# A change to a kernel

A Trainium2 kernel in raw Bass. Each change is traced through the code before it is run; then its result is given, and at the end why.

## The inputs

From the reference program:

~~~python
D_MODEL = 1024
BATCH = 1
SEQ = 128
DEPTH = 1
DEC_BATCH = 1
DEC_SEQ = 512
PAST_LEN = 128
GRID_W = 64
Q_BLOCK = 128
RMS_EPS = 1e-6
ROPE_THETA = 10000.0
N_MOD = 6
H_A = 8
KV_A = 2
HD_A = 128
H_B = 8
Q_LORA = 256
KV_LORA = 128
NOPE_B = 128
ROPE_B = 64
VD_B = 128
N_EXPERTS = 64
TOP_K = 8
N_GROUPS = 8
TOPK_GROUPS = 4
D_EXPERT = 256
D_SHARED = 256
ROUTED_SCALE = 2.5
EXPERT_BLOCK = 128
IN_SIZES = (H_A * HD_A, KV_A * HD_A, KV_A * HD_A, Q_LORA, KV_LORA, ROPE_B, D_MODEL, D_MODEL)
D_IN = H_A * HD_A + 2 * KV_A * HD_A + Q_LORA + KV_LORA + ROPE_B + 2 * D_MODEL
kernel_name = 'hybrid_gqa_mla_moe_diffusion_step'
~~~

The reference program's inputs, by name, type and shape:

~~~text
x_prompt: float32 [1, 128, 1024]
x_sample: float32 [1, 512, 1024]
c: float32 [1, 1024]
cache_gqa_k: float32 [1, 1, 2, 128, 128]
cache_gqa_v: float32 [1, 1, 2, 128, 128]
cache_mla_ckv: float32 [1, 1, 128, 128]
cache_mla_krope: float32 [1, 1, 128, 64]
c_ctx: float32 [1024]
w_mod: float32 [1, 1024, 6144]
b_mod: float32 [1, 6144]
norm1_g: float32 [1, 1024]
norm2_g: float32 [1, 1024]
w_in: float32 [1, 1024, 4032]
gqa_qn: float32 [1, 128]
gqa_kn: float32 [1, 128]
mla_qa_g: float32 [1, 256]
mla_kva_g: float32 [1, 128]
w_qb: float32 [1, 256, 1536]
w_kvb: float32 [1, 128, 2048]
mla_qn_nope: float32 [1, 128]
mla_qn_rope: float32 [1, 64]
mla_kn_nope: float32 [1, 128]
mla_kn_rope: float32 [1, 64]
w_oa: float32 [1, 1024, 1024]
w_ob: float32 [1, 1024, 1024]
w_out: float32 [1, 1024, 1024]
w_router: float32 [1, 1024, 64]
router_bias: float32 [1, 64]
w_e1: float32 [1, 64, 1024, 256]
w_e3: float32 [1, 64, 1024, 256]
w_e2: float32 [1, 64, 256, 1024]
w_s1: float32 [1, 1024, 256]
w_s3: float32 [1, 1024, 256]
w_s2: float32 [1, 256, 1024]
~~~

## The kernel

This version passes the check below. Parts that the changes do not touch are left out, as marked.

~~~python
from contextlib import ExitStack
import numpy as np
import concourse.bass as bass
from concourse import mybir
F32 = mybir.dt.float32
F32R = mybir.dt.float32r
I32 = mybir.dt.int32
ALU = mybir.AluOpType
ACT = mybir.ActivationFunctionType
AX_X = mybir.AxisListType.X
AX_XY = mybir.AxisListType.XY
P = 128
D = 1024
SEQ, LAT, PAST = 128, 512, 128
TOK = SEQ + LAT
NT = TOK // P
KT = D // P
# ... lines 18 to 21 left out
HA, KVA, HD = 8, 2, 128
HB, QL, KVL, NOPE, ROPE, VD = 8, 256, 128, 128, 64, 128
KEYS = TOK + PAST
NK = KEYS // P
NE, TOPK, NG, TOPG = 64, 8, 8, 4
FE = 256
# ... lines 28 to 31 left out
RING = 4
# ... lines 33 to 42 left out
    def at(self, off, *shape, rows=P):
        n = int(np.prod(shape))
        t, base = (self.tensors[0], 0) if off < self.border else (self.tensors[1], self.border)
        v = t[0:rows, off - base:off - base + n]
        if len(shape) == 2:
            v = v.rearrange("p (a b) -> p a b", a=shape[0])
        if len(shape) == 3:
            v = v.rearrange("p (a b c) -> p a b c", a=shape[0], b=shape[1])
        return v
# ... lines 52 to 55 left out
def build(nc, I, O, S, ctx):
    def sb(name, shape, dt=F32):
        return ctx.enter_context(nc.sbuf_tensor(name, shape, dt))
    def sem(name):
        return ctx.enter_context(nc.semaphore(name))
    M_H, M_OA, M_OB, M_R, M_SC, M_TB = 0, 5120, 10240, 15360, 31744, 40320
    M_END = M_TB + 9728
    mem_at = -(-nc.sbuf_base // 32) * 32
    mem = Mem(sb("mem_h", [P, M_OA]), sb("mem", [P, M_END - M_OA]), M_OA)
# ... lines 65 to 68 left out
    cols = sb("cols", [P, 84])
    modc = sb("modc", [P, 16, 2])
    small = sb("small", [P, 128])
    nhalf = sb("nhalf", [P, 16])
    psum = ctx.enter_context(nc.psum_tensor("psum", [P, 4096], F32))
    def bank(b, n=1):
        return psum[:, b * 512:(b + n) * 512]
# ... lines 76 to 113 left out
    rows = mem.at(M_SC + 5120, 128, rows=84)
# ... lines 115 to 121 left out
    w_mod_v = I["w_mod"][0].rearrange("(k p) n -> p k n", p=P)
# ... lines 123 to 132 left out
    with nc.Block() as block:
        @block.sync
        def _(sp):
            def load_mod(c, half):
                k = half * KT // 2
                sp.dma_start(wmod[c][:, k:k + KT // 2, :], w_mod_v[:, k:k + KT // 2, c * 512:(c + 1) * 512])\
                  .then_inc(s_wm[2 * c + half], 16)
# ... lines 140 to 168 left out
        def _(pool):
            pool.memset(nhalf[:, :], -0.5).then_inc(s_p, 1)
            pool.memset(invlen[:, 0:2], 1.0 / HD).then_inc(s_p, 1)
            pool.memset(invlen[:, 2:3], 1.0 / QL).then_inc(s_p, 1)
            pool.memset(invlen[:, 3:4], 1.0 / KVL).then_inc(s_p, 1)
            pool.memset(invlen[:, 4:5], 1.0 / ROPE).then_inc(s_p, 1)
            pool.wait_ge(s_sqx, NT)
            pool.wait_ge(s_p, 5)
            pool.tensor_scalar(ss, ss, 1.0 / D, EPS, ALU.mult, ALU.add).then_inc(s_p, 1)
            pool.wait_ge(s_p, 6)
            pool.tensor_tensor(rstd, ss, nhalf[:, 0:NT], ALU.pow).then_inc(s_rstd, 1)
# ... lines 180 to 201 left out
        def _(dve):
# ... lines 203 to 220 left out
            for t in range(NT):
                y = min(t, 1)
                dve.wait_ge(s_xT, t + 1)
                for k in range(4):
                    ins = dve.tensor_scalar(hT[:, k, t * P:(t + 1) * P],
# ... lines 226 to 229 left out
        def _(pe):
# ... lines 231 to 234 left out
            for c in range(4):
                for k in range(KT):
                    if k % (KT // 2) == 0:
                        pe.wait_ge(s_wm[2 * c + min(k, 1)], 16)
                    mm = pe.matmul(bank(c)[0:2, :], cols[:, k:k + 9:8], wmod[c][:, k, :],
# ... lines 240 to 302 left out
    CHUNKS = (("q", 0, 512), ("kv", C_KA, 512), ("lat", C_CQ, 448), ("q", 512, 512))
    UNITS = [(c, t) for c in range(4) for t in range(NT)]
    GROUPS = {"q": 4, "kv": 2, "lat": 3}
    AHEAD = {1: (0, 3), 2: (3, 6), 3: (6, KT)}
    def project_mla(pe, h, t):
# ... lines 308 to 311 left out
        for k in range(2):
            mm = pe.matmul(pZ[:, 640 + t * ROPE:640 + (t + 1) * ROPE], cqT[:, k, t * P:(t + 1) * P],
# ... lines 314 to 321 left out
    with nc.Block() as block:
# ... lines 323 to 346 left out
        def _(pe):
            def project(i):
# ... lines 349 to 357 left out
                for k in range(KT):
                    if i == 0:
                        pe.wait_ge(s_wlP if k % 2 else s_wlV, k // 2 + 1)
                    xh, xl = hHi[:, k, t * P:(t + 1) * P], hLo[:, k, t * P:(t + 1) * P]
                    pe.matmul(out, xh, zHi[b][:, k, 0:w], start=(k == 0), stop=False)
                    pe.matmul(out, xl, zHi[b][:, k, 0:w], start=False, stop=False)
                    mm = pe.matmul(out, xh, zLo[b][:, k, 0:w], start=False, stop=(k == KT - 1))
                mm.then_inc(s_z, 1)
            def turn(i):
# ... lines 367 to 371 left out
                kind = CHUNKS[UNITS[i][0]][0]
# ... lines 373 to 391 left out
        def _(act):
# ... lines 393 to 399 left out
            def squares(i):
                c, t = UNITS[i]
                kind = CHUNKS[c][0]
# ... lines 403 to 415 left out
            def untangle(i):
                c, t = UNITS[i]
                kind = CHUNKS[c][0]
                act.wait_ge(s_zT, i + 1)
                ps = bank(4 + i % 2)
                if kind == "q":
                    h = 4 * (c // 3)
                    ins = act.activation(qT[:, h:h + 4, t * P:(t + 1) * P], ps.rearrange("p (h t) -> p h t", h=4),
                                         ACT.Copy)
                elif kind == "kv":
                    ins = take_keys(ps, key_col(t))
                else:
# ... lines 428 to 430 left out
                    ins = take_latent(ps, key_col(t))
# ... lines 432 to 454 left out
        def _(pool):
            def weights_lo(c, ks):
                w, b = CHUNKS[c][2], c % 2
                for k in ks:
                    pool.wait_ge(s_wh, KT * c + k + 1)
                    pool.tensor_tensor(zLo[b][:, k, 0:w], wz[b][:, k, 0:w], zHi[b][:, k, 0:w].bitcast(F32),
                                       ALU.subtract).then_inc(s_wlP, 1)
            weights_lo(0, range(1, KT, 2))
            for i, (c, t) in enumerate(UNITS):
                g = GROUPS[CHUNKS[c][0]]
                pool.wait_ge(s_zm, i + 1)
                pool.tensor_tensor(zrs[i % 2][:, 0:g], zss[i % 2][:, 0:g], nhalf[:, 0:g], ALU.pow).then_inc(s_zr, 1)
                if t in AHEAD and c < 3:
                    weights_lo(c + 1, range(*AHEAD[t]))
        @block.vector
        def _(dve):
# ... lines 471 to 482 left out
            def sums(i):
                c, t = UNITS[i]
                kind, g, ss, q = CHUNKS[c][0], GROUPS[CHUNKS[c][0]], zss[i % 2], zq[i % 2]
                dve.wait_ge(s_zq, i + 1)
                if kind == "lat":
                    for j, (a, w) in enumerate(((0, QL), (256, KVL), (384, ROPE))):
                        ins = dve.tensor_reduce(ss[:, j:j + 1], q[:, a:a + w], AX_X, ALU.add)
# ... lines 490 to 495 left out
            def apply(i):
                c, t = UNITS[i]
                kind, g, rs = CHUNKS[c][0], GROUPS[CHUNKS[c][0]], zrs[i % 2]
# ... lines 499 to 521 left out
                for a, b in ((0, h), (h, 0)):
                    ins = dve.tensor_tensor(r3[:, :, a:a + h], n3[:, :, b:b + h],
# ... lines 524 to 526 left out
            def lows(ps, col, keys, rope):
                if keys:
                    ins = dve.tensor_tensor(kLoA[:, :, col:col + P], ps[:, 0:256].rearrange("p (g t) -> p g t", g=KVA),
                                            kHiA[:, :, col:col + P].bitcast(F32), ALU.subtract)
                if rope:
                    ins = dve.tensor_tensor(krLo[:, col:col + P], ps[0:ROPE, 3 * P:4 * P],
# ... lines 533 to 550 left out
            for i in range(n):
# ... lines 552 to 556 left out
                if i == 2:
                    tables(CqB, CkB, CqB, gB, ROPE, SCALE_B)
                    tables(SqB, SkB, SqB, gB, ROPE, SCALE_B)
                    dve.sem_inc(s_gd, 1)
# ... lines 561 to 565 left out
    hz = mem.at(M_TB, 960)
    hq = mem.at(M_TB + 960, 1280)
    hr = mem.at(M_TB + 2240, 320)
    nmax = small[:, 48:53]
    rsum = small[:, 56:61]
    rinv = small[:, 64:69]
# ... lines 572 to 582 stand in the diff
    w_oa_v = I["w_oa"][0].rearrange("(k p) n -> p k n", p=P)
    w_ob_v = I["w_ob"][0].rearrange("(k p) n -> p k n", p=P)
    s_mwf = sem("s_mwf")
    def attend(kind, oT, q_of, k_of, v_of, at):
        mla = kind == "b"
        pr = [mem.at(at[b], 640) for b in range(2)]
        pT = mem.at(at[2], 5, LAT)
# ... lines 590 to 596 stand in the diff
        N = len(TILES)
        SB = 1 if mla else 2
        rT = [bank(7), pZ[:, 640:768]]
        def score_tile(n):
            b = 1 if mla else n % 2
            if TILES[n][1] == 0:
                return psum[:, 1024 * b:1024 * b + P]
            return psum[:, 1024 * b:1024 * (b + 1)].rearrange("p (a c) -> p a c", a=2)[:, :, 0:320]
# ... lines 605 to 610 left out
        with nc.Block() as block:
            if mla:
                @block.sync
                def _(sp):
# ... lines 615 to 636 stand in the diff
                    mm = project_mla(pe, h, t)
                    if t == NT - 1:
                        mm.then_inc(s["Z"], 1)
                def turn_q(h):
# ... lines 641 to 644 left out
                    if h:
                        pe.wait_ge(s["Ce"], h)
# ... lines 647 to 649 left out
                def scores(n):
                    h, t = TILES[n]
                    if t == 0 and mla:
                        pe.wait_ge(s["qe"], 3 * h + 3)
                        pe.wait_ge(s["ql"], 3 * h + 3)
                        pe.wait_ge(s["kl"], h + 1)
                    elif t == 0:
                        pe.wait_ge(s["ql"], h + 1)
# ... lines 658 to 662 left out
                    for a, (c, w) in enumerate([(0, P)] if t == 0 else [(P, 320), (P + 320, 320)]):
# ... lines 664 to 666 left out
                        mm = pe.matmul(o, qh[:, tok], kl[:, key], start=False, stop=not mla)
                        if mla:
                            pe.matmul(o, qs[:, tok], krHH[:, key], start=False, stop=False)
                            mm = pe.matmul(o, qs[0:ROPE, tok], krLo[:, key], start=False, stop=True)
                    mm.then_inc(s["S"], 1)
# ... lines 672 to 681 left out
                def values(n):
                    h, t = TILES[n]
                    v = v_of(h)
                    pe.wait_ge(s["TeV"], n + 1)
# ... lines 686 to 693 stand in the diff
                    if t == 1 and h:
                        pe.wait_ge(s["Oe"], h)
                    for j, kt in enumerate(KEY_TILES):
                        mm = pe.matmul(pO[:, (t - 1) * P:t * P], v[:, kt, :], pT[:, j, (t - 1) * P:t * P],
# ... lines 698 to 710 stand in the diff
                for n in range(N + 2):
                    if n < N:
                        h, t = TILES[n]
                        if mla and h + 1 < nh and t == NT - 1:
                            turn_q(h + 1)
                        scores(n)
                        if mla and h + 1 < nh and t == 0:
                            for p in range(NT):
                                project(h + 1, p)
                    if 1 <= n <= N:
# ... lines 721 to 728 stand in the diff
                    act.wait_ge(s["Z"], h + 1)
                    act.activation(hz[:, 0:960], pZ[:, 0:960], ACT.Square).then_inc(s["sq"], 1)
                def take_q(h):
                    act.wait_ge(s["QT"], h + 1)
                    qh, ql, qs = q_of(h)
                    act.activation(qh, pZ[:, 0:TOK], ACT.Copy, scale=qk_gain).then_inc(s["qe"], 1)
                    act.activation(qs[:, 4 * P:TOK], rT[1], ACT.Copy).then_inc(s["qe"], 1)
                    act.wait_ge(s["QR"], h + 1)
                    act.activation(qs[:, 0:4 * P], rT[0], ACT.Copy).then_inc(s["qe"], 1)
# ... lines 738 to 744 left out
                def take_p(n):
                    t = TILES[n][1]
                    act.wait_ge(s["T"], n + 1)
                    act.activation(pT[:, 4, (t - 1) * P:t * P], pT_ps[:, 512:640], ACT.Copy).then_inc(s["TeA"], 1)
# ... lines 749 to 772 left out
                def _(pool):
                    def keys(h):
                        kh, kl = k_of(h)
                        if h >= 2:
                            pool.wait_ge(s["S"], NT * (h - 1))
                        pool.tensor_copy(kh, kB[:, h, :]).then_inc(s["kh"], 1)
                        pool.wait_ge(s["kh"], h + 1)
                        pool.tensor_tensor(kl, kB[:, h, :], kh.bitcast(F32), ALU.subtract).then_inc(s["kl"], 1)
                    keys(0)
                    for h in range(nh):
                        pool.wait_ge(s["ms"], h + 1)
                        pool.tensor_tensor(hrs, hss, nhalf[:, 0:2 * NT], ALU.pow).then_inc(s["rs"], 1)
                        if h + 1 < nh:
                            keys(h + 1)
            else:
                @block.gpsimd
                def _(pool):
                    for h in range(nh):
                        qh, ql, _ = q_of(h)
                        if h >= 2:
                            pool.wait_ge(s["S"], NT * (h - 1))
                        pool.tensor_copy(qh, qT[:, h, :]).then_inc(s["qh"], 1)
                        pool.wait_ge(s["qh"], h + 1)
                        pool.tensor_tensor(ql, qT[:, h, :], qh.bitcast(F32), ALU.subtract).then_inc(s["ql"], 1)
            @block.vector
            def _(dve):
# ... lines 799 to 830 left out
                def remainder(h):
                    qh, ql, qs = q_of(h)
                    low = slice(ROPE, P)
                    dve.wait_ge(s["qe"], 3 * h + 2)
                    dve.scalar_tensor_tensor(out=ql, in0=pZ[:, 0:TOK], scalar=qk_gain, in1=qh.bitcast(F32),
                                             op0=ALU.mult, op1=ALU.subtract).then_inc(s["ql"], 1)
                    dve.tensor_tensor(qs[low, 4 * P:TOK], rT[1][low, :], qs[low, 4 * P:TOK].bitcast(F32), ALU.subtract)\
                       .then_inc(s["ql"], 1)
                    dve.wait_ge(s["qe"], 3 * h + 3)
                    dve.tensor_tensor(qs[low, 0:4 * P], rT[0][low, :], qs[low, 0:4 * P].bitcast(F32), ALU.subtract)\
                       .then_inc(s["ql"], 1)
                def maximum(n):
                    t = TILES[n][1]
                    dve.wait_ge(s["S"], n + 1)
# ... lines 845 to 854 left out
                def take_p(n):
                    t = TILES[n][1]
                    dve.wait_ge(s["T"], n + 1)
                    if t == 0:
                        dve.tensor_copy(pTc, pT_ps[:, 0:P]).then_inc(s["TeV"], 1)
# ... lines 860 to 876 stand in the diff
                    if n >= 1:
                        take_p(n - 1)
                    if n < N:
                        normalise(n)
                        h, t = TILES[n]
                        if mla and h + 1 < nh:
# ... lines 883 to 885 left out
                                scale(h + 1)
                            if t == 2:
# ... lines 888 to 901 stand in the diff
    qLoA = fp32r("qa_lo", M_OA, HA, TOK)
    attend("a", oA, lambda h: (qHiA[h % 2][:, :], qLoA[:, h, :], None),
           lambda h: (kHiA[:, h // (HA // KVA), :], kLoA[:, h // (HA // KVA), :]),
           lambda h: vA[:, :, h // (HA // KVA), :], (M_R + 8448, M_R + 9088, M_R))
    kB = mem.at(M_R, HB, KEYS)
    vB = mem.at(M_R + 6144, NK, HB, VD)
    kz = [mem.at(M_SC + 2048 + KEYS * b, KEYS) for b in range(2)]
    kn = [mem.at(M_SC + 2048 + KEYS * (2 + b), KEYS) for b in range(2)]
    kss = [small[:, 100 + 6 * b:106 + 6 * b] for b in range(2)]
    krs = [small[:, 112 + 6 * b:118 + 6 * b] for b in range(2)]
    names = ("kv", "sq", "ss", "ms", "rs", "kn", "v", "T", "e")
    sk = {n: nc.alloc_semaphore(name=f"s_k_{n}") for n in names}
    KV = NOPE + VD
    pKV = [psum[:, 1536 * b:1536 * (b + 1)].rearrange("p (k c) -> p k c", c=KV) for b in range(2)]
    pKT = psum[:, 3072:3072 + KEYS]
    with nc.Block() as block:
        @block.sync
        def _(sp):
            sp.dma_start(wqb, I["w_qb"][0].rearrange("(k p) n -> p k n", p=P)).then_inc(s_wqb, 16)
        @block.tensor
        def _(pe):
            pe.wait_ge(s_wkvb, 16)
            def expand(h, b, first=False):
                if not first:
                    pe.wait_ge(sk["v"], h)
                for kt in range(NK):
                    mm = pe.matmul(pKV[b][:, kt, :], ckvT[:, kt * P:(kt + 1) * P], wkvb[:, bass.ds(h * KV, KV)],
# ... lines 929 to 949 left out
        def _(act):
            def squares(h, b):
                act.wait_ge(sk["kv"], h + 1)
                act.activation(kz[b].rearrange("p (k d) -> p k d", k=NK), pKV[b][:, :, 0:NOPE], ACT.Square)\
                   .then_inc(sk["sq"], 1)
            def take_v(h, b):
                act.wait_ge(sk["kn"], h + 1)
                act.activation(vB[:, :, bass.ds(h, 1), :].rearrange("p k a d -> p k (a d)"), pKV[b][:, :, NOPE:KV],
                               ACT.Copy).then_inc(sk["v"], 1)
            act.sem_inc(sk["v"], 1)
            squares(0, 0)
            with act.Fori(0, HB // 2 - 1) as i:
                for b in range(2):
                    squares(2 * i + b + 1, 1 - b)
                    take_v(2 * i + b, b)
            squares(HB - 1, 1)
            take_v(HB - 2, 0)
            take_v(HB - 1, 1)
        @block.gpsimd
        def _(pool):
            with pool.Fori(0, HB // 2) as i:
                for b in range(2):
                    pool.wait_ge(sk["ms"], 2 * i + b + 1)
                    pool.tensor_tensor(krs[b], kss[b], nhalf[:, 0:NK], ALU.pow).then_inc(sk["rs"], 1)
# ... lines 974 to 1002 left out
    for b, o in enumerate((wkvb_at, mem_at + 4 * (M_SC + 1024))):
        qB.append([nc.alloc_sbuf_tensor_at(f"qb_{n}{b}", [P, TOK], F32R, offset=o + 4 * TOK * j)[:, :]
                   for j, n in enumerate(("hi", "lo", "rope"))])
    kHiB = [fp32r(f"kb_hi{b}", o, KEYS) for b, o in enumerate((M_TB + 8960, M_SC + 2944))]
    kLoB = fp32r("kb_lo", M_R, HB, KEYS)
    attend("b", oB, lambda h: qB[h % 2], lambda h: (kHiB[h % 2][:, :], kLoB[:, h, :]), lambda h: vB[:, :, h, :],
           (M_TB + 3200, M_SC + 3712, M_SC + 4352))
    HALF = TOK // 2
    def wparts(name, byte):
        return nc.alloc_sbuf_tensor_at(name, [P, 2, KT, P], F32R, offset=byte)
    oAHi, oALo = parts("oa_hi", mem_at + 4 * M_R), parts("oa_lo", mem_at + 4 * M_OA)
    oBHi, oBLo = parts("ob_hi", mem_at + 4 * M_OA), parts("ob_lo", mem_at + 4 * M_OB)
# ... lines 1015 to 1028 stand in the diff
            for phase in range(2):
                do(phase, 8 * phase, 0, 0)
                do(phase, 8 * phase + 1, 1, 1)
                with eng.Fori(1, KT // 2) as i:
                    for b in range(2):
# ... lines 1034 to 1055 stand in the diff
                        cols_ = slice(f * HALF, (f + 1) * HALF)
                        out = bank(4 * b + 2 * q + f)[:, 0:HALF]
                        for k in range(KT):
                            if isinstance(c, int) and j == 0 and f == 0 and q == 1:
                                pe.wait_ge(sg["xl"], 8 * phase + k + 1)
                            pe.matmul(out, whi[b][:, q, k, :], hi[:, k, cols_], start=(k == 0), stop=False)
                            pe.matmul(out, whi[b][:, q, k, :], lo[:, k, cols_], start=False, stop=False)
                            mm = pe.matmul(out, wlo[b][:, q, k, :], hi[:, k, cols_], start=False,
# ... lines 1064 to 1069 stand in the diff
                if isinstance(c, int) and c == 0:
                    act.wait_ge(s_mwf, 32)
# ... lines 1072 to 1075 left out
                for q in range(2):
                    act.activation(whi[b][:, q, :, :], wraw[b][:, q], ACT.Copy).then_inc(sg["wh"], 1)
# ... lines 1078 to 1083 stand in the diff
                    rows_hi(oAHi, oA)
                if isinstance(c, int) and c == 8:
                    act.wait_ge(sg["mm"], 8)
                    rows_hi(oBHi, oB)
                if not last:
# ... lines 1089 to 1098 stand in the diff
                with act.Fori(1, KT // 2 - phase) as i:
                    for b in range(2):
# ... lines 1101 to 1106 stand in the diff
                for q in range(2):
                    pool.wait_ge(sg["wh"], 2 * c + q + 1)
                    pool.tensor_tensor(wlo[b][:, q, :, :], wraw[b][:, q], whi[b][:, q, :, :].bitcast(F32),
                                       ALU.subtract).then_inc(sg["wl"], 1)
            over_chunks(pool, weights_lo)
        @block.vector
        def _(dve):
            def rows_lo(n, hi, lo, raw):
# ... lines 1115 to 1125 stand in the diff
                    m = mT[:, bass.ds(j, 1), f * HALF:(f + 1) * HALF].rearrange("p a t -> p (a t)")
                    y = bank(4 * b + 2 + f)[:, 0:HALF]
                    if phase == 0:
                        dve.tensor_tensor(m, sig[f], y, ALU.mult).then_inc(sg["m"], 1)
                    else:
                        dve.tensor_tensor(part[f], sig[f], y, ALU.mult).then_inc(sg["x"], 1)
                if phase == 1:
                    dve.wait_ge(sg["x"], 2 * c - 14)
# ... lines 1134 to 1139 stand in the diff
    modb = mem.at(M_OA, 8, D)
    h2T = hT
    x1 = mem.at(M_TB, NT, D)
    xres = [mem.at(M_TB + 5120 + 1024 * b, D) for b in range(2)]
    h2 = mem.at(M_TB + 7168, D)
    h2p = mem.at(M_TB + 8192, D)
    wr = mem.at(M_OB + 3072, KT, NE)
    rbias = mem.at(M_SC + 8392, NE)
    sc = mem.at(M_OB + 3584, NT, NE)
    RS1, RS2 = small[:, 0:1], small[:, 1:2]
    sel = mem.at(M_OB + 3904, NT, NE)
    wn = mem.at(M_OB + 4224, NT, NE)
    rsc = mem.at(M_OB + 4544, 576)
# ... lines 1153 to 1157 left out
    enum, gtri, pnum = cst[:, 256:320], cst[:, 320:384], cst[:, 384:385]
    triX, triI = cst[0:NE, 385:449], cst[0:NE, 449:513]
# ... lines 1160 to 1167 stand in the diff
    s_tin = sem("s_tin")
    s_tz = sem("s_tz")
# ... lines 1170 to 1172 left out
    s_modb = sem("s_modb")
# ... lines 1174 to 1178 left out
    sr = {n: sem(f"s_r_{n}") for n in names}
    sh = {n: sem(f"s_sh_{n}") for n in ("h", "si", "g", "T", "te", "y", "ye")}
    def shared_up(pe, t, out):
        for k in range(KT):
            mm = pe.matmul(out.rearrange("p (a n) -> p a n", a=2), h2T[:, k, t * P:(t + 1) * P],
# ... lines 1184 to 1188 left out
    def select(dve, t):
# ... lines 1190 to 1192 left out
        for g in range(NG):
            ins = dve.max(gm8[:, g, :], bia[:, g * 8:g * 8 + 8])
# ... lines 1195 to 1213 left out
        dve.sem_inc(s_sel, 1)
# ... lines 1215 to 1217 left out
        chain(dve.tensor_scalar(wn[:, t, :], wn[:, t, :], wsum, ROUTED_SCALE, ALU.mult, ALU.mult))
        select_chain[0] = chain.n
# ... lines 1220 to 1229 stand in the diff
            sp.dma_start(cst[:, :], I["route_consts"]).then_inc(s_cst, 16)
            for a, n in enumerate(("w_s1", "w_s3")):
                sp.dma_start(w13[SH][:, a], I[n][0].rearrange("(k p) n -> p k n", p=P)).then_inc(s_shw, 16)
            sp.dma_start(w2[SH], I["w_s2"][0].rearrange("(f p) n -> p f n", p=P)).then_inc(s_shw, 16)
# ... lines 1234 to 1236 left out
            sp.dma_start(S["slots"].rearrange("(p n) w -> p n w", n=NBLK), tabs[:, 0:NBLK, :]).then_inc(s_tin, 16)
            for t in range(NT):
                if t >= 1 and t + 1 < NT:
                    sp.wait_ge(sr["x"], 2 * t)
                    sp.dma_start(xres[(t + 1) % 2], I["x_sample"][0, t * P:(t + 1) * P, :])\
                      .then_inc(s_xr[(t + 1) % 2], 16)
                sp.wait_ge(sr["hp"], t + 1)
# ... lines 1244 to 1258 stand in the diff
                if t >= 1:
                    pe.wait_ge(sr["teV"], t)
                    pe.wait_ge(sr["teA"], t)
                for k in range(KT):
                    tr = pe.transpose(bank(4, 2)[:, k * P:(k + 1) * P], h2[:, k * P:(k + 1) * P], ident[:, :])
                tr.then_inc(sr["T"], 1)
            def router(t):
                if t == 0:
                    pe.wait_ge(s_wr, 16)
                pe.wait_ge(sr["teV"], t + 1)
                pe.wait_ge(sr["teA"], t + 1)
                if t >= 1:
                    pe.wait_ge(sr["sc"], t)
                for k in range(KT):
                    mm = pe.matmul(bank(6)[:, t * NE:(t + 1) * NE], h2T[:, k, t * P:(t + 1) * P], wr[:, k, :],
                                   start=(k == 0), stop=(k == KT - 1))
                mm.then_inc(sr["lg"], 1)
# ... lines 1276 to 1285 left out
        def _(act):
            for t in range(NT):
                act.wait_ge(sr["x"], 2 * t + 2)
                if t >= 1:
                    act.wait_ge(sr["hp"], t)
                    act.wait_ge(s_hp, 16 * t)
                act.activation(h2p, x1[:, t, :], ACT.Square, accum_out=RS1).then_inc(sr["sq"], 1)
                act.wait_ge(sr["h"], 2 * t + 2)
                act.activation(h2p.rearrange("q (k p) -> q k p", k=KT), h2.rearrange("q (p k) -> q k p", k=KT),
                               ACT.Copy).then_inc(sr["hp"], 1)
                act.wait_ge(sr["T"], t + 1)
                act.activation(h2T[:, 4:8, t * P:(t + 1) * P], bank(5).rearrange("p (k t) -> p k t", k=4), ACT.Copy)\
                   .then_inc(sr["teA"], 1)
                act.wait_ge(sr["lg"], t + 1)
                act.activation(sc[:, t, :], bank(6)[:, t * NE:(t + 1) * NE], ACT.Sigmoid).then_inc(sr["sc"], 1)
        @block.gpsimd
        def _(pool):
            for t in range(NT):
                pool.wait_ge(sr["sq"], t + 1)
                pool.tensor_scalar(RS1, RS1, 1.0 / D, EPS, ALU.mult, ALU.add).then_inc(sr["ms"], 1)
                pool.wait_ge(sr["ms"], t + 1)
# ... lines 1307 to 1313 stand in the diff
                y = min(t, 1)
                dve.wait_ge(sr["a"], t + 1)
                dve.wait_ge(s_xr[t % 2], 16 * (t // 2 + 1))
                dve.tensor_tensor(x1[:, t, :], bank(2 * (t % 2), 2), modb[:, 2 + y, :], ALU.mult)\
# ... lines 1318 to 1323 stand in the diff
                    dve.wait_ge(sr["hp"], t)
                dve.scalar_tensor_tensor(out=h2, in0=x1[:, t, :], scalar=RS2, in1=modb[:, 4 + y, :],
                                         op0=ALU.mult, op1=ALU.mult).then_inc(sr["h"], 1)
                dve.wait_ge(sr["h"], 2 * t + 1)
                dve.tensor_tensor(h2, h2, modb[:, 6 + y, :], ALU.add).then_inc(sr["h"], 1)
                if 1 <= t < NT - 1:
                    select(dve, t - 1)
                dve.wait_ge(sr["T"], t + 1)
                dve.tensor_copy(h2T[:, 0:4, t * P:(t + 1) * P], bank(4).rearrange("p (k t) -> p k t", k=4))\
                   .then_inc(sr["teV"], 1)
# ... lines 1334 to 1367 left out
    s_w13 = [sem(f"s_w13_{u}") for u in range(RING)]
    s_w2 = [sem(f"s_w2_{u}") for u in range(RING)]
    w13_src = [I[n][0].rearrange("e (p k) n -> p e k n", k=KT) for n in ("w_e1", "w_e3")]
    w2_src = I["w_e2"][0].rearrange("e (p f) n -> p e f n", p=P)
    def load_w13(sp, n, u):
        for a in range(2):
            sp.dma_start(w13[u][:, a], w13_src[a][:, bass.ds(n, 1)].rearrange("p e k n -> p (e k) n"))\
              .then_inc(s_w13[u], 16)
    def load_w2(sp, n, u):
        sp.dma_start(w2[u], w2_src[:, bass.ds(n, 1)].rearrange("p e f n -> p (e f) n")).then_inc(s_w2[u], 16)
    xg = [mem.at(B0 + 768 + 1024 * b, D) for b in range(2)]
    yb = [mem.at(M_H + 4096, D), mem.at(B0 + 2816, D)]
# ... lines 1380 to 1386 stand in the diff
    gi = [sb(f"gi{b}", [P, 1], I32) for b in range(2)]
    si = [sb(f"si{b}", [P, 1], I32) for b in range(2)]
    names = ("gi", "si", "Tx", "xh", "xl", "h13", "l13", "u", "sl", "g", "Th", "te", "y", "ye", "z")
# ... lines 1390 to 1394 left out
    pX, pH, pG, pY = psum[:, 0:1024], bank(2), bank(3), psum[:, 2048:3072]
# ... lines 1396 to 1398 left out
    with nc.Block() as block:
        @block.sync
        def _(sp):
            for u in range(SH):
                load_w13(sp, u, u)
                load_w2(sp, u, u)
            sp.wait_ge(s_zero, 1)
            for t in range(NT):
                sp.dma_start(S["sums1"][t * P:(t + 1) * P, :], xg[1]).then_inc(s_acc0, 16)
            for t in range(NT - 1):
                sp.wait_ge(sh["ye"], t + 1)
                sp.dma_start(S["sums"][t * P:(t + 1) * P, :], ysh[:, t, :]).then_inc(s_acc, 16)
            sp.wait_ge(s_tsc, 16 * NT * TOPK)
            sp.dma_start(tabs[:, 0:NBLK, :], S["slots"].rearrange("(r a n) w -> a r n w", a=16, n=NBLK))\
              .then_inc(s_tab, 16)
            sp.wait_ge(sh["ye"], NT)
            sp.dma_start(S["sums"][(NT - 1) * P:NT * P, :], ysh[:, NT - 1, :]).then_inc(s_acc, 16)
        @block.tensor
        def _(pe):
# ... lines 1418 to 1422 left out
            def down(t):
# ... lines 1424 to 1426 left out
                for c in range(2):
                    for f in range(2):
                        mm = pe.matmul(bank(2 + c), gT[:, f, :], w2[SH][:, f, c * 512:(c + 1) * 512],
# ... lines 1430 to 1445 left out
            mm = place(NT - 1, NT - 1)
# ... lines 1447 to 1461 left out
        def _(act):
            def silu(t):
                act.wait_ge(sh["h"], t + 1)
                act.activation(hs, up_bank(t)[:, 0:FE], ACT.Silu).then_inc(sh["si"], 1)
            silu(0)
            for t in range(NT):
                act.wait_ge(sh["T"], t + 1)
                act.activation(gT.rearrange("p f t -> p (f t)"), bank(1)[:, 0:256], ACT.Copy).then_inc(sh["te"], 1)
                if t + 1 < NT:
                    act.wait_ge(sh["g"], t + 1)
                    silu(t + 1)
                act.wait_ge(sh["y"], t + 1)
                act.activation(ysh[:, t, :], bank(2, 2), ACT.Copy).then_inc(sh["ye"], 1)
# ... lines 1475 to 1554 left out
    with nc.Block() as block:
# ... lines 1556 to 1636 left out
        def _(pe):
# ... lines 1638 to 1641 left out
            def step(n, i, u, guard):
# ... lines 1643 to 1647 left out
                def down():
# ... lines 1649 to 1653 left out
                    for c in range(2):
                        cs = slice(c * 512, (c + 1) * 512)
                        for f in range(2):
                            mm = pe.matmul(pY[:, cs], gT[:, f, :], w2[v][:, f, cs], start=(f == 0), stop=(f == 1))
# ... lines 1658 to 1663 left out
                def up():
                    pe.wait_ge(se["xl"], 2 * n + 2)
                    pe.wait_ge(se["l13"], 2 * n + 2)
                    for k in range(KT):
                        mm = thrice(pH.rearrange("p (a n) -> p a n", a=2), xHi[:, k, :], xLo[:, k, :],
# ... lines 1669 to 1758 left out
        def _(sp):
            for t in range(NT):
                sp.dma_start(yt[:, t, :], sums[0][t * P:(t + 1) * P, :]).then_inc(s_yt[t], 16)
                sp.dma_start(yt1[:, t, :], sums[1][t * P:(t + 1) * P, :]).then_inc(s_yt[t], 16)
        @block.scalar
        def _(act):
            for t in range(NT):
                act.wait_ge(s_cc, t + 1)
                dst = O["yp"][0] if t == 0 else O["ys"][0, (t - 1) * P:t * P, :]
                act.dma_start(dst, yt[:, t, :]).then_inc(s_fin, 16)
            act.wait_ge(s_fin, 16 * NT)
        @block.vector
        def _(dve):
            for t in range(NT):
                r = yt[:, t, :]
                dve.wait_ge(s_yt[t], 32)
                dve.tensor_tensor(r, r, yt1[:, t, :], ALU.add).then_inc(s_cb, 1)
                dve.wait_ge(s_cb, 2 * t + 1)
                dve.tensor_tensor(r, r, g2b[:, min(t, 1), :], ALU.mult).then_inc(s_cb, 1)
                dve.wait_ge(s_cb, 2 * t + 2)
                dve.tensor_tensor(r, r, x1[:, t, :], ALU.add).then_inc(s_cc, 1)
# ... lines 1780 to 1818 left out
def kernel(**inputs):
# ... lines 1820 to 1822 left out
    arrays, ins = {}, {}
    for name, a in [(n, inputs[n]) for n in _INS] + list(constants().items()):
        a = np.ascontiguousarray(a)
        arrays[f"in_{name}"] = a
# ... lines 1827 to 1833 stand in the diff
        "sums1": nc.dram_tensor("sums1", [TOK, D], F32, kind="Internal").ap(),
    }
    program(nc, ins, outs, scratch)
    r = run_bass_kernel_spmd(nc, [arrays], core_ids=[0])
    return tuple(r.results[0][f"out_{n}"] for n, _ in _OUTS)
~~~

## The check

Each version is built for the chip and then run in the instruction-level simulator with its race detector on. The run must end, and the outputs must be finite and agree with the reference within bounds. A version can fail by a data race, a semaphore race, a deadlock, NaN or inf, wrong values, a read of memory that it has not written, or a refusal by the build. The simulator fills memory that was never written with NaN and refuses most reads of bytes that still belong to an earlier tile.

## Change 1, to the kernel above

~~~diff
--- before.py
+++ after.py
@@ -572,11 +572,7 @@
     hss = small[:, 72:82]
     hrs = small[:, 88:98]
     MODS = 4
-    wmh = mem.at(M_R + 3072, KT, 512)
-    modrow = mem.at(M_OB, MODS * D, rows=2)
-    gainrow = mem.at(M_OB + MODS * D, D, rows=2)
-    pM = bank(7)[0:2, :]
-    s_mrow = sem("s_mrow")
+    s_mrow = [sem(f"s_mrow{b}") for b in range(2)]
     KEY_TILES = [1, 2, 3, 4, 5]
     wraw = [wkvb.rearrange("p (q k n) -> p q k n", q=2, k=KT),
             mem.at(M_TB + 4096, 2048).rearrange("p (q k n) -> p q k n", q=2, k=KT)]
@@ -590,7 +586,7 @@
         pTc = mem.at(at[2] + 2560, P)
         names = ("S", "nm", "exp", "ri", "pn", "T", "TeV", "TeA", "O", "Oe", "C", "Ce") + (
             ("Z", "sq", "ss", "ms", "rs", "qn", "rot", "q", "QT", "QR", "qe", "ql", "kh", "kl") if mla else
-            ("qh", "ql", "wmA", "wmB", "br", "Ma", "Mb", "Me", "mr"))
+            ("qh", "ql"))
         s = {n: nc.alloc_semaphore(name=f"s_{kind}_{n}") for n in names}
         nh = HA
         TILES = [(h, t) for h in range(nh) for t in range(NT)]
@@ -615,22 +611,6 @@
                     sp.wait_ge(s["S"], NT * (nh - 1))
                     for q, w, c in ((0, w_in_v, C_GA), (1, w_oa_v, 0)):
                         sp.dma_start(wraw[0][:, q], w[:, :, c:c + P]).then_inc(s_mwf, 16)
-            else:
-                @block.sync
-                def _(sp):
-                    sp.dma_start(modrow, I["b_mod"][:, 2 * D:6 * D].to_broadcast([2, MODS * D])).then_inc(s["br"], 16)
-                    sp.dma_start(gainrow, I["norm2_g"].to_broadcast([2, D])).then_inc(s["br"], 16)
-                    for h in range(nh):
-                        c = 2 * D + 512 * h
-                        for half, (done, got) in enumerate((("Ma", "wmA"), ("Mb", "wmB"))):
-                            k = 4 * half
-                            if h:
-                                sp.wait_ge(s[done], h)
-                            sp.dma_start(wmh[:, k:k + 4, :], w_mod_v[:, k:k + 4, c:c + 512]).then_inc(s[got], 16)
-                    sp.wait_ge(s["mr"], 1)
-                    sp.dma_start(S["mod_rows"].rearrange("(v y) d -> y v d", y=2),
-                                 modrow.rearrange("y (v d) -> y v d", v=MODS)).then_inc(s_mrow, 16)
-                    sp.wait_ge(s_mrow, 16)
             @block.tensor
             def _(pe):
                 def project(h, t):
@@ -686,8 +666,6 @@
                     if t == 0:
                         if h:
                             pe.wait_ge(s["Ce"], h)
-                            if not mla:
-                                pe.wait_ge(s["Me"], h)
                         pe.matmul(pC, v[:, 0, :], pTc, start=True, stop=True).then_inc(s["C"], 1)
                         return
                     pe.wait_ge(s["TeA"], late(n))
@@ -698,13 +676,6 @@
                                        start=(j == 0), stop=(j == 4))
                     if t == NT - 1:
                         mm.then_inc(s["O"], 1)
-                def modulation(h, part):
-                    pe.wait_ge(s["wmA" if part == 0 else "wmB"], 16 * (h + 1))
-                    if part == 0:
-                        pe.wait_ge(s["Ce"], h + 1)
-                    for k in range(4 * part, 4 * part + 4):
-                        mm = pe.matmul(pM, cols[:, k:k + 9:8], wmh[:, k, :], start=(k == 0), stop=(k == KT - 1))
-                    mm.then_inc(s["Ma" if part == 0 else "Mb"], 1)
                 if mla:
                     pe.sem_inc(s["Z"], 1)
                     turn_q(0)
@@ -721,8 +692,6 @@
                         turn_p(n - 1)
                     if n >= 2:
                         values(n - 2)
-                    if n < N and t >= 3 and not mla:
-                        modulation(h, t - 3)
             @block.scalar
             def _(act):
                 def squares(h):
@@ -860,17 +829,11 @@
                     else:
                         dve.tensor_copy(pT[:, 0:4, (t - 1) * P:t * P],
                                         pT_ps[:, 0:512].rearrange("p (j q) -> p j q", j=4)).then_inc(s["TeV"], 1)
-                def take_mod(h):
-                    dve.wait_ge(s["Mb"], h + 1)
-                    row = modrow[:, h * 512:(h + 1) * 512]
-                    dve.tensor_tensor(row, row, pM, ALU.add).then_inc(s["Me"], 1)
                 if mla:
                     sums(0)
                     scale(0)
                     rotate(0)
                     remainder(0)
-                else:
-                    dve.wait_ge(s["br"], 32)
                 for n in range(N + 1):
                     if n < N:
                         maximum(n)
@@ -888,14 +851,6 @@
                                 rotate(h + 1)
                             if t == 3:
                                 remainder(h + 1)
-                        if not mla and t == 0 and h:
-                            take_mod(h - 1)
-                if not mla:
-                    take_mod(nh - 1)
-                    dve.wait_ge(s["Me"], nh)
-                    row = modrow[:, 2 * D:3 * D]
-                    dve.scalar_tensor_tensor(out=row, in0=row, scalar=1.0, in1=gainrow, op0=ALU.add, op1=ALU.mult)\
-                       .then_inc(s["mr"], 1)
         nc.clear_and_free_semaphores(list(s.values()))
         nc.all_engine_barrier()
     qHiA = [fp32r(f"qa_hi{b}", M_R + 7168 + 640 * b, TOK) for b in range(2)]
@@ -1015,14 +970,20 @@
     mT = mem.at(M_R + 6144, KT, TOK)
     whi = [wparts(f"w_hi{b}", mem_at + 4 * (M_TB + 2048 * b)) for b in range(2)]
     wlo = [wparts("w_lo0", wkvb_at), wparts("w_lo1", mem_at + 4 * (M_TB + 4096))]
-    wout = mem.at(M_SC + 1024, KT - 1, D)
-    wout7 = mem.at(M_R + 11264, 1, D)
+    wout = [mem.at(M_R + D * k, D) for k in range(6)] + [mem.at(M_SC + 6144, D), mem.at(M_R + 11264, D)]
+    MC = MODS * D // 16
+    wmh = [mem.at(M_SC + 2048 + 2048 * b, KT, MC) for b in range(2)]
+    macc = [[mem.at(M_TB + 7424 + 2 * MC * b + MC * y, MC) for y in range(2)] for b in range(2)]
+    brow = [mem.at(M_TB + 8448 + MC * b, MC) for b in range(2)]
+    mrow = [mem.at(M_TB + 8960 + MC * b, MC, rows=2) for b in range(2)]
+    pick = small[:, 124:127]
+    s_wmh = [sem(f"s_wmh{b}") for b in range(2)]
     w_out_v = I["w_out"][0].rearrange("(k p) n -> p k n", p=P)
     sig = [mem.at(M_TB + 6144 + HALF * f, HALF) for f in range(2)]
     part = [mem.at(M_TB + 6784 + HALF * f, HALF) for f in range(2)]
     s_mw = [sem(f"s_mw{b}") for b in range(2)]
     s_wout = sem("s_wout")
-    names = ("wh", "wl", "xh", "xl", "g", "mm", "sig", "x", "m")
+    names = ("wh", "wl", "xh", "xl", "g", "mm", "sig", "x", "m", "set", "mac", "ma", "mo")
     sg = {n: nc.alloc_semaphore(name=f"s_g_{n}") for n in names}
     with nc.Block() as block:
         def over_chunks(eng, do):
@@ -1034,22 +995,40 @@
                         do(phase, 2 * i + 8 * phase + b, 2 * i + b, b)
         @block.sync
         def _(sp):
+            def load_mod(c, b):
+                if not (isinstance(c, int) and c < 2):
+                    sp.wait_ge(sg["ma"], c - 1)
+                sp.dma_start(wmh[b], w_mod_v[:, :, bass.ds(c * MC + 2 * D, MC)]).then_inc(s_wmh[b], 16)
+                sp.dma_start(brow[b][0:1, :], I["b_mod"][:, bass.ds(c * MC + 2 * D, MC)]).then_inc(s_wmh[b], 16)
             def load(phase, c, j, b):
                 if isinstance(c, int) and c == 0:
+                    sp.wait_ge(sg["set"], 5)
+                    load_mod(0, 0)
                     return
                 if not (isinstance(c, int) and c == 1):
                     sp.wait_ge(sg["mm"], c - 1)
                 for q, (w, o) in enumerate((((w_in_v, C_GA), (w_oa_v, 0)), ((w_in_v, C_GB), (w_ob_v, 0)))[phase]):
                     sp.dma_start(wraw[b][:, q], w[:, :, bass.ds(j * P + o, P)]).then_inc(s_mw[b], 16)
-                if isinstance(c, int) and c == 1:
-                    sp.dma_start(wout, w_out_v[:, 0:KT - 1, :]).then_inc(s_wout, 16)
-                    sp.dma_start(wout7, w_out_v[:, KT - 1:KT, :]).then_inc(s_wout, 16)
+                load_mod(c, b)
+                if isinstance(c, int) and c == 9:
+                    for k in range(KT):
+                        sp.dma_start(wout[k], w_out_v[:, k, :]).then_inc(s_wout, 16)
             over_chunks(sp, load)
         @block.tensor
         def _(pe):
+            def gather_mod(c, b):
+                pe.wait_ge(sg["ma"], c)
+                for f in range(2):
+                    out = bank(4 * b + f)[0:2, HALF:HALF + MC // 2]
+                    for y in range(2):
+                        mm = pe.matmul(out, pick[:, 1 - y:3 - y], macc[1 - b][y][:, f * MC // 2:(f + 1) * MC // 2],
+                                       start=(y == 0), stop=(y == 1))
+                return mm
             def chunk(phase, c, j, b):
                 if not (isinstance(c, int) and c < 2):
                     pe.wait_ge(sg["m"], 2 * c - 2)
+                if not (isinstance(c, int) and c == 0):
+                    gather_mod(c, b)
                 for q, (hi, lo) in enumerate((((hHi, hLo), (oAHi, oALo)), ((hHi, hLo), (oBHi, oBLo)))[phase]):
                     pe.wait_ge(sg["wl"], 2 * c + q + 1)
                     for f in range(2):
@@ -1064,6 +1043,8 @@
                                            stop=(k == KT - 1))
                     mm.then_inc(sg["g" if q == 0 else "mm"], 1)
             over_chunks(pe, chunk)
+            pe.wait_ge(sg["m"], 30)
+            gather_mod(16, 0).then_inc(sg["g"], 1)
         @block.scalar
         def _(act):
             def weights_hi(c, b):
@@ -1078,6 +1059,15 @@
             def rows_hi(hi, raw):
                 for k in range(KT):
                     act.activation(hi[:, k, :], raw[:, k, :], ACT.Copy).then_inc(sg["xh"], 1)
+            def take_mod(c, b):
+                if not (isinstance(c, int) and c < 3):
+                    act.wait_ge(s_mrow[1 - b], c * 8 + 8 * b - 16)
+                act.activation(mrow[1 - b].rearrange("p (a n) -> p a n", a=2),
+                               psum[0:2, 2048 * b:2048 * b + 1024].rearrange("p (a n) -> p a n", a=2)
+                               [:, :, HALF:HALF + MC // 2], ACT.Copy).then_inc(sg["mo"], 1)
+            def store_mod(c, b):
+                act.wait_ge(sg["mo"], c)
+                act.dma_start(S["mod_rows"][:, bass.ds(c * MC - MC, MC)], mrow[1 - b]).then_inc(s_mrow[1 - b], 16)
             def do(phase, c, j, b, last=False):
                 if isinstance(c, int) and c == 0:
                     weights_hi(0, 0)
@@ -1089,10 +1079,13 @@
                     weights_hi(c + 1, 1 - b)
                 act.wait_ge(sg["g"], c + 1)
                 if not (isinstance(c, int) and c == 0):
+                    take_mod(c, b)
                     act.wait_ge(sg["m"], 2 * c)
                 for f in range(2):
                     ins = act.activation(sig[f], bank(4 * b + f)[:, 0:HALF], ACT.Sigmoid)
                 ins.then_inc(sg["sig"], 1)
+                if not (isinstance(c, int) and c == 0):
+                    store_mod(c, b)
             for phase in range(2):
                 do(phase, 8 * phase, 0, 0)
                 do(phase, 8 * phase + 1, 1, 1)
@@ -1101,6 +1094,9 @@
                         do(phase, 2 * i + 8 * phase + b, 2 * i + b, b)
             do(1, 14, 6, 0)
             do(1, 15, 7, 1, last=True)
+            act.wait_ge(sg["g"], 17)
+            take_mod(16, 0)
+            store_mod(16, 0)
         @block.gpsimd
         def _(pool):
             def weights_lo(phase, c, j, b):
@@ -1115,11 +1111,25 @@
                 for k in range(KT):
                     dve.wait_ge(sg["xh"], 8 * n + k + 1)
                     dve.tensor_tensor(lo[:, k, :], raw[:, k, :], hi[:, k, :].bitcast(F32), ALU.subtract).then_inc(sg["xl"], 1)
+            def accumulate(c, b):
+                dve.wait_ge(s_wmh[b], 16 * c + 32 - 16 * b)
+                for k in range(KT):
+                    for y in range(2):
+                        if k:
+                            dve.wait_ge(sg["mac"], 16 * c + 2 * k + y - 1)
+                        ins = dve.scalar_tensor_tensor(out=macc[b][y], in0=wmh[b][:, k, :],
+                                                       scalar=cols[:, k + 8 * y:k + 8 * y + 1],
+                                                       in1=brow[b] if k == 0 else macc[b][y],
+                                                       op0=ALU.mult, op1=ALU.add)
+                        ins.then_inc(sg["mac"], 1)
+                dve.wait_ge(sg["mac"], 16 * c + 16)
+                dve.sem_inc(sg["ma"], 1)
             def combine(phase, c, j, b):
                 if isinstance(c, int) and c == 0:
                     rows_lo(0, oAHi, oALo, oA)
                 if isinstance(c, int) and c == 8:
                     rows_lo(1, oBHi, oBLo, oB)
+                accumulate(c, b)
                 dve.wait_ge(sg["sig"], c + 1)
                 dve.wait_ge(sg["mm"], c + 1)
                 for f in range(2):
@@ -1134,6 +1144,10 @@
                     for f in range(2):
                         m = mT[:, bass.ds(j, 1), f * HALF:(f + 1) * HALF].rearrange("p a t -> p (a t)")
                         dve.tensor_tensor(m, m, part[f], ALU.add).then_inc(sg["m"], 1)
+            for b in range(2):
+                dve.memset(brow[b], 0.0).then_inc(sg["set"], 1)
+            for v in range(3):
+                dve.memset(pick[:, v:v + 1], float(v == 1)).then_inc(sg["set"], 1)
             over_chunks(dve, combine)
     nc.clear_and_free_semaphores(list(sk.values()) + list(sg.values()))
     nc.all_engine_barrier()
@@ -1160,8 +1174,10 @@
     recs = mem.at(M_SC + 8192, NT * TOPK, 4).bitcast(I32)
     kidx = mem.at(M_SC + 8352, NT * TOPK).bitcast(I32)
     tabs = mem.at(M_TB + 9288, NBLK + RING + 1, 4).bitcast(I32)
-    w13 = [mem.at(M_R + 6144 * ((u + 1) % RING), 2, KT, FE) for u in range(RING)]
-    w2 = [mem.at(M_R + 6144 * ((u + 1) % RING) + 4096, 2, D) for u in range(RING)]
+    SLOT = (1, 0, 3, 2)
+    w13 = [mem.at(M_R + 6144 * SLOT[u], 2, KT, FE) for u in range(RING)]
+    w2 = [mem.at(M_R + 6144 * SLOT[u] + 4096, 2, D) for u in range(RING)]
+    gainb = mem.at(M_SC + 2048, D)
     SH = RING - 1
     s_cst = sem("s_cst")
     s_rec = sem("s_rec")
@@ -1220,10 +1236,13 @@
     with nc.Block() as block:
         @block.sync
         def _(sp):
-            sp.wait_ge(s_mrow, 16)
+            for b in range(2):
+                sp.wait_ge(s_mrow[b], 16 * 8)
             sp.dma_start(xres[0], I["x_prompt"][0]).then_inc(s_xr[0], 16)
             for r, a in enumerate((2, 3, 6, 7, 4, 5, 0, 1)):
-                sp.dma_start(modb[:, a, :], S["mod_rows"][r:r + 1, :].to_broadcast([P, D])).then_inc(s_modb, 16)
+                row = S["mod_rows"][r % 2:r % 2 + 1, r // 2 * D:(r // 2 + 1) * D]
+                sp.dma_start(modb[:, a, :], row.to_broadcast([P, D])).then_inc(s_modb, 16)
+            sp.dma_start(gainb, I["norm2_g"].to_broadcast([P, D])).then_inc(s_modb, 16)
             sp.dma_start(xres[1], I["x_sample"][0, 0:P, :]).then_inc(s_xr[1], 16)
             sp.dma_start(wr, I["w_router"][0].rearrange("(k p) n -> p k n", p=P)).then_inc(s_wr, 16)
             sp.dma_start(rbias, I["router_bias"].to_broadcast([P, NE])).then_inc(s_rb, 16)
@@ -1244,15 +1263,14 @@
                 sp.dma_start(S["h2"][t * P:(t + 1) * P, :], h2p).then_inc(s_hp, 16)
         @block.tensor
         def _(pe):
-            pe.wait_ge(s_wout, 32)
+            pe.wait_ge(s_wout, 16 * KT)
             def out_proj(t):
                 if t >= 2:
                     pe.wait_ge(sr["x"], 2 * (t - 2) + 2)
                 for c in range(2):
                     for k in range(KT):
                         mm = pe.matmul(bank(2 * (t % 2) + c), mT[:, k, t * P:(t + 1) * P],
-                                       (wout[:, k, c * 512:(c + 1) * 512] if k < KT - 1 else
-                                        wout7[:, 0, c * 512:(c + 1) * 512]), start=(k == 0), stop=(k == KT - 1))
+                                       wout[k][:, c * 512:(c + 1) * 512], start=(k == 0), stop=(k == KT - 1))
                 mm.then_inc(sr["a"], 1)
             def turn(t):
                 pe.wait_ge(sr["h"], 2 * (t + 1))
@@ -1307,7 +1325,7 @@
                 pool.tensor_tensor(RS2, RS1, nhalf[:, 0:1], ALU.pow).then_inc(sr["rs"], 1)
         @block.vector
         def _(dve):
-            dve.wait_ge(s_modb, 16 * 8)
+            dve.wait_ge(s_modb, 16 * 9)
             dve.wait_ge(s_rb, 16)
             dve.wait_ge(s_cst, 16)
             for t in range(NT):
@@ -1318,6 +1336,11 @@
                    .then_inc(sr["x"], 1)
                 dve.wait_ge(sr["x"], 2 * t + 1)
                 dve.tensor_tensor(x1[:, t, :], x1[:, t, :], xres[t % 2], ALU.add).then_inc(sr["x"], 1)
+                if t == 0:
+                    for a in (4, 5):
+                        dve.scalar_tensor_tensor(out=modb[:, a, :], in0=modb[:, a, :], scalar=1.0, in1=gainb,
+                                                 op0=ALU.add, op1=ALU.mult).then_inc(sr["c"], 1)
+                    dve.wait_ge(sr["c"], 2)
                 dve.wait_ge(sr["rs"], t + 1)
                 if t >= 1:
                     dve.wait_ge(sr["T"], t)
@@ -1380,7 +1403,7 @@
     def halves(name, byte, *shape):
         return nc.alloc_sbuf_tensor_at(name, [P, *shape], F32R, offset=byte)
     wHi13 = [halves(f"e_whi13_{b}", mem_at + 4 * o, 2, KT, FE) for b, o in enumerate((M_H, M_OA + 2048))]
-    ring_at = [mem_at + 4 * (M_R + 6144 * ((u + 1) % RING)) for u in range(RING)]
+    ring_at = [mem_at + 4 * (M_R + 6144 * SLOT[u]) for u in range(RING)]
     wLo13 = [halves(f"e_wlo13_{u}", ring_at[u], 2, KT, FE) for u in range(RING)]
     xHi, xLo = halves("e_xhi", wkvb_at, KT, P), halves("e_xlo", wkvb_at + 4 * 1024, KT, P)
     held = sb("held", [1, 2])
@@ -1827,7 +1850,7 @@
         ins[name] = nc.dram_tensor(f"in_{name}", a.shape, mybir.dt.from_np(a.dtype), kind="ExternalInput").ap()
     outs = {n: nc.dram_tensor(f"out_{n}", s, F32, kind="ExternalOutput").ap() for n, s in _OUTS}
     scratch = {
-        "mod_rows": nc.dram_tensor("mod_rows", [8, D], F32, kind="Internal").ap(),
+        "mod_rows": nc.dram_tensor("mod_rows", [2, 4 * D], F32, kind="Internal").ap(),
         "h2": nc.dram_tensor("h2", [TOK, D], F32, kind="Internal").ap(),
         "slots": nc.dram_tensor("slots", [P * NBLK, 4], I32, kind="Internal").ap(),
         "sums": nc.dram_tensor("sums", [TOK, D], F32, kind="Internal").ap(),
~~~

### Trace

1. The diff, in order.
   - The modulation buffers and block leave attention "a" (`wmh`, `modrow`, `pM`, semaphores `wmA`, `Ma`, `Me`, `br`, `mr`), and `s_mrow` becomes a pair.
   - The gate block gains `wmh`, `macc`, `brow`, `mrow`, `pick`, `s_wmh` and counters `set`, `mac`, `ma`, `mo`. `wout` becomes eight separate pieces.
   - The engines gain `load_mod`, `gather_mod`, `take_mod`, `store_mod` and `accumulate`.
   - The routing block gains `SLOT`, `gainb`, new waits and a scale step on `sr["c"]`. `mod_rows` becomes [2, 4D].

2. Removal in attention "a". PE waited for `Me` before `pC`, and the only writer that `Me` protected against was `modulation` on `pM`, which leaves with it. The DVE wait on `br` protected only `modrow`. The TensorE waits on `Ce`, `TeV`, `TeA` and `Oe` outside `modulation` stay. No remaining line names a removed semaphore.

3. Space, in words. `MC` = 4096/16 = 256.
   - In M_TB: `whi` 0–4096, `wlo[1]` 4096–6144, `sig` 6144–6784, `part` 6784–7424, `macc` 7424–8448, `brow` 8448–8960, `mrow` 8960–9472, limit 9728.
   - In M_SC: `wmh` 2048–6144, `wout[6]` 6144–7168.
   - In M_R: `wout[0..5]` 0–6144, `mT` 6144–11264, `wout[7]` 11264–12288.

   Nothing printed collides, except that `wout[0..4]` lies on `oAHi` (M_R, 5120 words). Is `oAHi` still read then? The load sits at c = 9 after `sp.wait_ge(sg["mm"], c - 1)`, that is 8. The eighth `mm` is the last matmul of chunk 7, the last reader of phase 0, and the Trainium skill says matmuls complete in program order. `rows_lo(0)` was waited for through `xl`. This closes.

4. Load counts. Each `load_mod` adds 32 to `s_wmh[b]`. The wait is `16 * c + 32 - 16 * b`: c=0 gives 32, c=1 gives 32, c=8 gives 160 (fifth load, 5·32), c=15 gives 256 (eighth load). All match. A refill at c≥2 waits `ma` ≥ c-1, so chunk c-2 has been accumulated and `wmh[b]`, `brow[b]` are free. Loads for one slot therefore never overlap on one semaphore.

5. `accumulate`. Instruction 2k+y needs its predecessor 2(k-1)+y, complete at `mac` = 16c+2k+y-1, which is the wait. For c=15, k=7, y=1 that is 254 of 256. `ma` follows a wait for 16c+16, so the bare `sem_inc` comes after completed writes.

   May DVE overwrite `macc[b]` while PE still reads chunk c-2? That reader is `gather_mod(c-1)`, ahead of chunk c-1's last matmul; `combine(c-1)` already waited `mm` ≥ c. Closed by that wait.

6. First writers. `brow` is zeroed on all partitions, then the DMA fills row 0 with the bias after `set` ≥ 5. `pick` = [0,1,0] is written before `set` reaches 5; SP, `s_wmh`, DVE and `ma` carry that order to PE. With y=0 the stationary is [1,0], with y=1 it is [0,1], so row y is the partition sum of `macc[y]`. The bias enters once. `cols[:, k + 8 * y]` selects the columns of the older `cols[:, k:k + 9:8]`.

7. PSUM. The gather writes columns 320–448 of banks 4b and 4b+1, partitions 0–1, as a finished group before the chunk's own `start`. The Trainium skill says a `first_mm` clears bits and not data, so the later group leaves the gathered numbers.

   Could ACT still be reading the banks of chunk c-2? PE waits `m` ≥ 2c-2, which follows DVE's wait on `sig`, which follows ACT's FIFO past `take_mod`. During `take_mod(c)`, which waits `g` ≥ c+1, PE is on banks 4b+2, 4b+3 or the other half. The tail `gather_mod(16, 0)` waits `m` ≥ 30, meaning chunk 14 is combined. It raises `g` to 17, and ACT waits 17.

8. Stores. c=1 and c=2 are the first stores of `mrow[0]` and `mrow[1]`. Reuse at c=3 waits 24+8-16 = 16; c=4 waits 16; c=8 waits 48 after stores 2, 4, 6; c=16 waits 112 after seven stores. In the loop c=2 waits 0, which is harmless. Each slot ends at 128, which is what SP waits for. Chunk c-1 goes to column (c-1)·256, and routing reads row r%2, block r//2, the same v,y order as before.

9. Deadlock. Chunk c on PE needs `ma` ≥ c, thus `load_mod(c-1)`, thus `mm` ≥ c-2. ACT's `weights_hi(c+1)` needs SP's load after `mm` ≥ c and `ma` ≥ c-1 from the preceding `load_mod(c)`. DVE reaches `accumulate(8)` after `rows_lo(1)`, whose `xh` ACT emits after `mm` ≥ 8. Every edge points to an earlier chunk, so no cycle forms.

10. DMA in flight at the end. The last store reads `mrow[1]` (M_TB+9216–9472), while `tabs` starts at M_TB+9288 and `h2p` lies at 8192–9216. DVE's first printed wait is `s_modb` ≥ 144, which follows SP's two `s_mrow` waits. ACT writes `h2p` only after `sr["x"]`. Pool starts with `sr["sq"]`. All printed engines are held.

11. Ring slots. `SLOT` = (1,0,3,2) is a permutation, used for `w13`, `w2` and `ring_at` alike. Shared weights now take M_R+12288–M_SC+2048, disjoint from `wout`, `mT` and `gainb` (slot 3). The next block loads slots 1, 0 and 3, whose routing-block contents are then dead.

12. Routing scale. Nine DMAs give 144, as waited. `modb[4]` and `modb[5]` receive (1+scale)·gain before `h2` reads them, closed by `dve.wait_ge(sr["c"], 2)`. Is `sr["c"]` counted elsewhere? The diff adds no name, so the key must already exist in the left-out `names`; `select` keeps a running count in `chain.n`, and the semaphore it uses is in left-out lines. If it were `sr["c"]`, its waits would pass two increments early and a race would follow. No printed line shows that, so this stays an open doubt.

13. Weighing. Every printed count, address and order closes. The riskiest new access is `macc` between DVE and PE, closed by `dve.wait_ge(sg["mm"], c + 1)` of the preceding combine. The remaining doubt is the unseen use of `sr["c"]`. The forecast is a pass.

Verdict before the run: it passes the check (chance of passing: 64 in 100).

### Result

The version passed the check. It also gave the right result on a Trainium2 chip.

## Why change 1 passed

A near version failed with a semaphore race:

~~~text
SemaphoreRace: Activation (I-6507) waits for semaphore $158 s_mrow >= 16, which can be met by Activation (I-6461) (incremented it to 16) and also by Activation (I-6497) (incremented it to 32): on hardware the wait may pass after either.
~~~

From that version to this one:

~~~diff
--- before.py
+++ after.py
@@ -573,5 +573,5 @@
     hrs = small[:, 88:98]
     MODS = 4
-    s_mrow = sem("s_mrow")
+    s_mrow = [sem(f"s_mrow{b}") for b in range(2)]
     KEY_TILES = [1, 2, 3, 4, 5]
     wraw = [wkvb.rearrange("p (q k n) -> p q k n", q=2, k=KT),
@@ -1062,5 +1062,5 @@
             def take_mod(c, b):
                 if not (isinstance(c, int) and c < 3):
-                    act.wait_ge(s_mrow, 16 * c - 32)
+                    act.wait_ge(s_mrow[1 - b], c * 8 + 8 * b - 16)
                 act.activation(mrow[1 - b].rearrange("p (a n) -> p a n", a=2),
                                psum[0:2, 2048 * b:2048 * b + 1024].rearrange("p (a n) -> p a n", a=2)
@@ -1068,5 +1068,5 @@
             def store_mod(c, b):
                 act.wait_ge(sg["mo"], c)
-                act.dma_start(S["mod_rows"][:, bass.ds(c * MC - MC, MC)], mrow[1 - b]).then_inc(s_mrow, 16)
+                act.dma_start(S["mod_rows"][:, bass.ds(c * MC - MC, MC)], mrow[1 - b]).then_inc(s_mrow[1 - b], 16)
             def do(phase, c, j, b, last=False):
                 if isinstance(c, int) and c == 0:
@@ -1237,5 +1237,6 @@
         @block.sync
         def _(sp):
-            sp.wait_ge(s_mrow, 16 * 16)
+            for b in range(2):
+                sp.wait_ge(s_mrow[b], 16 * 8)
             sp.dma_start(xres[0], I["x_prompt"][0]).then_inc(s_xr[0], 16)
             for r, a in enumerate((2, 3, 6, 7, 4, 5, 0, 1)):
~~~

The weak spot is the reuse of the two `mrow` rows by ACT. Without a wait, `take_mod` could overwrite `mrow[1 - b]` while an earlier `store_mod` DMA is still reading it. The line that keeps it right is `act.wait_ge(s_mrow[1 - b], c * 8 + 8 * b - 16)`, with each store incrementing its own row's semaphore. At c = 3 it asks 16 of `s_mrow[0]`, and only the store of c = 1 can supply that; at c = 4 it asks 16 of `s_mrow[1]`, from c = 2. The wait comes before the next store into that row, so each semaphore has at most one store in flight.

The near version had one `s_mrow` and `16 * c - 32`. At c = 3 that is 16, but the stores of c = 1 and c = 2 had both been issued. The message names that shape: I-6507 waits for >= 16, which I-6461 (to 16) or I-6497 (to 32) can meet. The mapping of these ids to c = 3, 1 and 2 is likely, from the values. The message gives the deciding rule, and the Trainium skill on DMA supports it: two DMAs in flight that share a semaphore can fill each other's count, and one queue does not order completions. SP's final wait, 128 on each row, covers eight stores apiece.

The trace in hindsight. Step 8 decided it: its counts 16, 16, 48, 112 and 128 recount correctly, though it does not say why one shared semaphore fails. Step 13 named `macc` as riskiest instead.

Step 2: "protected only `modrow`" is false; the second `br` DMA loads `gainrow`, so 32 covered both. Also "the only writer that `Me` protected against" is too narrow: `Me` marked DVE's read of `pM` and its write of `modrow` as done, and DVE's own wait for `nh` ordered those writes before the scale step read them.

Step 3: "Nothing printed collides, except" overlooks overlaps that stood before the change, among them: `wraw[1]` lies on `wlo[1]` (M_TB+4096), and `oBHi` lies on `oALo` (M_OA).

Step 9: "Every edge points to an earlier chunk" is false; `pe.wait_ge(sg["wl"], 2 * c + q + 1)` and DVE's `sig` wait lie in the same chunk. The run ended, so no cycle.

Step 10: "All printed engines are held" overstates: PE waits for `s_wout`, not `s_mrow`.

Step 12 rested on left-out lines; the pass settles its `sr["c"]` doubt.

To carry over. When a change stores alternating buffers by DMA and reuses them, check whether the reuse wait counts one buffer's stores only; with two stores in flight on a single semaphore, either can meet a count meant for the older one alone.
